# A change to a kernel

A Trainium2 kernel in raw Bass. Each change is traced through the code before it is run; then its result is given, and at the end why.

## The inputs

From the reference program:

~~~python
D_MODEL = 1024
BATCH = 1
SEQ = 512
DEPTH = 2
GRID_W = 64
CTX_LEN = 256
HEAD_DIM = 64
D_MIX = D_MODEL
W_SC = D_MIX // 4
W_CF = D_MIX // 4
W_GA = D_MIX // 4
W_WA = D_MIX - W_SC - W_CF - W_GA
N_HEADS_GA = W_GA // HEAD_DIM
N_KV_GA = N_HEADS_GA // 2
N_HEADS_WA = W_WA // HEAD_DIM
N_KV_WA = N_HEADS_WA // 2
SC_WIDTH = 3
CF_WIDTH = 31
WINDOW = 128
BLOCK = 128
ROPE_THETA = 10000.0
N_GROUPS = 4
N_PER_GROUP = 8
N_EXPERTS = N_GROUPS * N_PER_GROUP
TOP_K = 2
D_EXPERT = D_MODEL // 2
MOE_BLOCK = 128
NORM_EPS = 1e-6
NEG = -1e30
PROJ_SIZES = (W_SC, W_SC, W_SC, 2 * W_CF,
              W_GA, N_KV_GA * HEAD_DIM, N_KV_GA * HEAD_DIM,
              W_WA, N_KV_WA * HEAD_DIM, N_KV_WA * HEAD_DIM)
D_IN = sum(PROJ_SIZES)
kernel_name = 'hybrid_head_group_flow_block'
_drawn_inputs = setup_inputs
def setup_inputs(seed: int = 0) -> dict:
    key = jax.random.key(seed)
    ks = iter(jax.random.split(key, 27))
    L, D = DEPTH, D_MODEL
    def nrm(shape, scale):
        return jax.random.normal(next(ks), shape, jnp.float32) * scale
    def gain(shape):
        return 1.0 + nrm(shape, 0.05)
    return {
        'x': nrm((BATCH, SEQ, D), 1.0),
        'c': nrm((BATCH, D), 1.0),
        'ctx': nrm((BATCH, CTX_LEN, D), 1.0),
        'c_ctx': nrm((D,), 1.0),
        'mod_w': nrm((L, D, 6 * D), 0.5 * D ** -0.5),
        'mod_b': nrm((L, 6 * D), 0.02),
        'norm1_g': gain((L, D)),
        'norm2_g': gain((L, D)),
        'w_in': nrm((L, D, D_IN), D ** -0.5),
        'conv_a_w': nrm((L, SC_WIDTH, W_SC), SC_WIDTH ** -0.5),
        'conv_b_w': nrm((L, CF_WIDTH, W_CF), CF_WIDTH ** -0.5),
        'conv_b_b': nrm((L, W_CF), 0.02),
        'ln_b_g': gain((L, W_CF)),
        'ln_b_b': nrm((L, W_CF), 0.02),
        'qn_c_g': gain((L, HEAD_DIM)),
        'kn_c_g': gain((L, HEAD_DIM)),
        'qn_d_g': gain((L, HEAD_DIM)),
        'kn_d_g': gain((L, HEAD_DIM)),
        'sink_d': nrm((L, N_HEADS_WA), 0.5),
        'w_out': nrm((L, D_MIX, D), D_MIX ** -0.5),
        'rg_w': nrm((L, D, N_GROUPS), D ** -0.5),
        'rg_b': nrm((L, N_GROUPS), 0.01),
        're_w': nrm((L, D, N_EXPERTS), D ** -0.5),
        're_b': nrm((L, N_EXPERTS), 0.01),
        'e_gate': nrm((L, N_EXPERTS, D, D_EXPERT), D ** -0.5),
        'e_up': nrm((L, N_EXPERTS, D, D_EXPERT), D ** -0.5),
        'e_down': nrm((L, N_EXPERTS, D_EXPERT, D), D_EXPERT ** -0.5),
    }
def setup_inputs(seed=0):
    import zlib
    import numpy as np
    out = dict(_drawn_inputs(seed))
    spreads = {}
    factors = {'ctx': 2.824,
     'conv_b_b': 7.803,
     'ln_b_g': 5.269,
     'ln_b_b': 8.0,
     'qn_c_g': 8.0,
     'kn_c_g': 8.0,
     'qn_d_g': 8.0,
     'kn_d_g': 8.0,
     'sink_d': 8.0,
     'rg_b': 52.759,
     're_b': 6.211}
    for name, (base, spread) in spreads.items():
        noise = np.random.default_rng([zlib.crc32(name.encode()), seed]).standard_normal(out[name].shape)
        drawn = base * np.exp(spread * noise) if base else spread * noise
        out[name] = __import__('jax').numpy.asarray(drawn.astype(out[name].dtype))
    for name, factor in factors.items():
        out[name] = (out[name] * factor).astype(out[name].dtype)
    return out
~~~

## The kernel

This version passes the check below. Parts that the changes do not touch are left out, as marked.

~~~python
from contextlib import ExitStack
import concourse.bass as bass
from concourse import mybir
F32 = mybir.dt.float32
I32 = mybir.dt.int32
U32 = mybir.dt.uint32
ACT = mybir.ActivationFunctionType
ALU = mybir.AluOpType
AX = mybir.AxisListType
P = 128
D = 1024
KD = D // P
# ... lines 13 to 15 left out
XT, CT = S // P, C // P
NT = XT + CT
TOK = S + C
HD = 64
# ... lines 20 to 22 left out
NE = NG * NPG
DE = 512
B = 64
MAXB = NE + 2 * TOK // B
# ... lines 27 to 33 left out
for _name, _width in (("ident", P), ("ones", P), ("before", P), ("mask_prev", P), ("mask_next", P),
                      ("cos", XT * HD), ("sin", XT * HD), ("slot", 2 * B), ("limit", 2 * TOK // B // 2),
# ... lines 36 to 48 left out
SLOT = 4096
# ... lines 50 to 69 left out
def chunk_of(layer, step):
# ... lines 71 to 73 left out
    if kind == "conv":
        first = 768 if n >= 6 else 512 if n >= 4 else 0
        return "w_in", layer, first, 256 if first == 512 else 512
# ... lines 77 to 80 left out
        if chunk_of(layer, step) not in chunks:
# ... lines 82 to 100 left out
    before = sum(chunks_in(m, slot) + pieces_in(m, slot) for m in range(layer))
# ... lines 102 to 105 left out
def hybrid_flow_block(nc, x, ctx_tokens, conditions, consts, smalls, rows, w_mod, w_in, w_out, w_router,
                      e_gate, e_up, e_down, out):
    stack = ExitStack()
    with stack:
# ... lines 110 to 116 left out
        y_dram = [nc.dram_tensor(f"y_dram{l}", ((2 * (TOK, S)[l] + B) * 2, D // 2), F32, kind="Internal").ap() for l in range(DEPTH)]
        mod_part = [nc.dram_tensor(f"mod_part{l}", (4, 2, 4 * D), F32, kind="Internal").ap() for l in range(DEPTH)]
        mod_vec = [nc.dram_tensor(f"mod_vec{l}", (2, 4 * D), F32, kind="Internal").ap() for l in range(DEPTH)]
        ring = sb("ring", [P, SLOTS, SLOT])
        xres = sb("xres", [P, NT, D])
        r1 = sb("r1", [P, 6144])
        r2 = sb("r2", [P, 6144])
        r3 = sb("r3", [P, 6144])
        const = sb("const", [P, N_CONST])
        small = sb("small", [P, DEPTH, N_SMALL])
        row = sb("row", [P, DEPTH, N_ROW])
        cond = sb("cond", [P, KD, 32])
        mod_row = sb("mod_row", [P, 512])
        mod = sb("mod", [P, DEPTH, 2 * KD, 2])
        mod_in = sb("mod_in", [P, 256])
        amp = sb("amp", [P, 2, KD])
        ssq = sb("ssq", [P, NT])
        rstd = sb("rstd", [P, NT])
        ln_rstd = sb("ln_rstd", [P, NT])
        qk_sum = sb("qk_sum", [P, 8])
        qk_std = sb("qk_std", [P, 8])
        qk_rstd = sb("qk_rstd", [P, 8])
        inverse = mod_row[:, 0:2 * P].rearrange("p (b n) -> p b n", b=2)
        inv_rows = mod_row[:, 2 * P:3 * P]
        stat = sb("stat", [P, 4, 4])
        nsink = sb("nsink", [P, DEPTH, 4])
        router_w = sb("router_w", [P, KD, NG + NE])
        h1T = r1[:, :].rearrange("p (i k t) -> p i k t", i=NT, k=KD)
        kT_pad = r1[:, 0:3072].rearrange("p (g kv t) -> p g kv t", g=2, kv=2)
        prob = r1[:, 3072:4608].rearrange("p (b n) -> p b n", b=2)
        probT = r1[:, 4608:6144].rearrange("p (b n) -> p b n", b=2)
        h2T = r1[:, 0:2048].rearrange("p (b k t) -> p b k t", b=2, k=KD)
        h2_tok = r1[:, 2048:4096].rearrange("p (b n) -> p b n", b=2)
        scratch = r1[:, 4096:5120].rearrange("p (b n) -> p b n", b=2)
        catT = r2[:, :].rearrange("p (k t) -> p k t", k=8)
        glu_w = 15 + S + 15 + C + 15
        glu = r2[:, 3072:3072 + 2 * glu_w].rearrange("p (i t) -> p i t", i=2)
# ... lines 154 to 160 stand in the diff
        hid = r2[:, 5376:5632]
        hidT = r2[:, 5632:5888].rearrange("p (j h t) -> p j h t", j=2, h=2)
        y_rows = r3[:, 4608:5120]
        xn = r3[:, :].rearrange("p (i n) -> p i n", i=NT)
        v_tok = r3[:, 0:1536].rearrange("p (i n) -> p i n", i=NT)
        qT = r3[:, 1536:4608].rearrange("p (i t) -> p i t", i=4)
        kT = r3[:, 4608:6144].rearrange("p (i t) -> p i t", i=2)
        cx_w = 1 + S + 1 + C + 1
        cx = r3[:, 1536:1536 + 2 * cx_w].rearrange("p (i t) -> p i t", i=2)
        conv_a = r3[:, 4608:6144].rearrange("p (i t) -> p i t", i=2)
        g1_b = r3[:, 0:2048].rearrange("p (j n) -> p j n", j=2)
        amp2_b = r3[:, 2048:4096].rearrange("p (j n) -> p j n", j=2)
        sh2_b = r3[:, 4096:6144].rearrange("p (j n) -> p j n", j=2)
        g2_rows = r1[:, 4096:5120].rearrange("p (j n) -> p j n", j=2)
        g2_block = r1[:, 5120:5632]
        y_pair = [v.rearrange("p (c n) -> p c n", c=2) for v in (
            r1[:, 0:2048], r1[:, 2048:4096], r2[:, 0:2048], r2[:, 2048:4096], r2[:, 4096:6144], r3[:, 4096:6144])]
        def part(first, *dims):
# ... lines 179 to 185 stand in the diff
                v = v.rearrange("p (a b c) -> p a b c", a=dims[0], b=dims[1])
            return v
        def cst(name):
            a, n = CONST[name]
            return const[:, a:a + n]
        def sml(layer, name):
            a, n = SMALL[name]
            return small[:, layer, a:a + n]
        ident, ones = cst("ident"), cst("ones")
        blk_table = sb("blk_table", [1, NE + 1], I32)
        list_gather = sb("list_gather", [P, MAXB + 2], U32)
        list_scatter = sb("list_scatter", [P, MAXB + 1], U32)
        list_context = sb("list_context", [P, MAXB + 1])
        idx_gather = sb("idx_gather", [P, 1], U32)
        idx_scatter = sb("idx_scatter", [P, 1], U32)
        gates = sb("gates", [P, 2, NT])
        ps = stack.enter_context(nc.psum_tensor("ps", [P, 8, 512], F32))
        ps_flat = ps[:, :, :].rearrange("p b n -> p (b n)")
        consts_in = sem("consts_in")
        latents_in, context_in = sem("latents_in"), sem("context_in")
        slot_in = [sem(f"slot_in{s}_") for s in range(HELD * len(KINDS))]
        vec = sem("vector_step")
        act_step = sem("scalar_step")
        cond_ready = sem("cond_ready")
        mod_psum = sems("mod_psum")
        mod_rows, mod_turned, mod_ready = sem("mod_rows"), sem("mod_turned"), sem("mod_ready")
        xn_ready = sem("xn_ready")
        rms_std = sems("rms_std")
        h1_psum, h1_act, h1_vec = sem("h1_psum"), sem("h1_act"), sem("h1_vec")
        conv_psum, conv_act, conv_mul = sems("conv_psum"), sem("conv_act"), sem("conv_mul")
        pads_ready = sem("pads_ready")
        qkv_psum, qk_square, qk_sums, qk_stds = sem("qkv_psum"), sem("qk_square"), sem("qk_sums"), sem("qk_stds")
        qk_scaled, qk_ready, qkT_psum, qkT_ready = sem("qk_scaled"), sem("qk_ready"), sem("qkT_psum"), sem("qkT_ready")
        conv_done, ln_psum, ln_centred, ln_sq = sems("conv_done"), sem("ln_psum"), sem("ln_centred"), sem("ln_sq")
        ln_stds, ln_rstds, ln_done = sems("ln_stds"), sems("ln_rstds"), sems("ln_done")
        s_psum, neg_max, exp_done, sink_exp = sems("s_psum"), sems("neg_max"), sems("exp_done"), sems("sink_exp")
# ... lines 222 to 229 left out
        h2_ready, h2_stored = sems("h2_ready"), sems("h2_stored")
# ... lines 231 to 233 left out
        chosen, rank_psum, onehots, list_psum, route_done = (sems("chosen"), sems("rank_psum"), sems("onehots"),
                                                             sems("list_psum"), sems("route_done"))
        idx_copied, gathered, scattered = sems("idx_copied"), sems("gathered"), sems("scattered")
# ... lines 237 to 246 left out
        def tiles_of(layer):
            return NT if layer == 0 else XT
# ... lines 249 to 256 left out
        def early_tiles(layer):
            return tiles_of(layer) - 2
        def units_of(layer):
            return [(i, g, kv, r) for i in range(tiles_of(layer)) for g in range(2) for kv in range(2) for r in range(2)]
# ... lines 261 to 287 left out
        def slot_ap(slot):
            return ring[:, slot, :] if slot < SLOTS else late_slots[slot - SLOTS]
# ... lines 290 to 292 left out
        def _(sp):
            sp.dma_start(const[:, :], consts).then_inc(consts_in, 16)
            sp.dma_start(small[:, :, :], smalls.rearrange("l p n -> p l n")).then_inc(consts_in, 16)
            sp.dma_start(cond[:, :, :], conditions).then_inc(consts_in, 16)
            for layer in range(DEPTH):
                sp.dma_start(row[:, layer, :], rows[layer].partition_broadcast(P)).then_inc(consts_in, 16)
            matrices = {"mod": w_mod, "w_in": w_in, "w_out": w_out}
            def used(layer, j):
# ... lines 301 to 306 left out
                return out_psum[m], tiles_of(m) * (a // 512 + 1)
            def load_chunk(layer, j):
# ... lines 309 to 311 left out
                sp.dma_start(ring[:, slot, 0:KD * width], src).then_inc(slot_in[slot], 16)
            experts_of = {"gate": e_gate, "up": e_up, "down": e_down}
            def load_piece(layer, kind, third, e):
                src = experts_of[kind][layer, bass.ds(e, 1), :, :].rearrange("o p n -> p (o n)")
                slot = piece_slot(layer, kind, third)
                sp.dma_start(slot_ap(slot), src).then_inc(slot_in[slot], 16)
            def reload(layer, third, e):
                end = blocks_up_to(e - HELD)
                sp.wait_ge(gate_psum[layer], end)
                load_piece(layer, "gate", third, e)
                sp.wait_ge(up_psum[layer], end)
                load_piece(layer, "up", third, e)
                sp.wait_ge(y_psum[layer], end)
                load_piece(layer, "down", third, e)
            def broadcasts(layer, first, end, signal):
                done = bc_ready[signal][layer]
                for b in range(first, end):
                    n, dst, j = bc_list(layer)[b]
                    src = mod_vec[layer][j:j + 1, n * D:(n + 1) * D]
                    if dst is g2_rows:
                        sp.dma_start(dst[0:HD, j, :], src[:, 0:512].partition_broadcast(HD)).then_inc(done, 16)
                        sp.dma_start(dst[HD:P, j, :], src[:, 512:D].partition_broadcast(HD)).then_inc(done, 16)
                    else:
                        sp.dma_start(dst[:, j, :], src.partition_broadcast(P)).then_inc(done, 16)
            def blocks_up_to(e):
                return sp.value_load(blk_table[0:1, bass.ds(e + 1, 1)], min_val=1, max_val=MAXB)
            for layer in range(DEPTH):
                n_chunks = len(CHUNKS[layer])
                for j in range(n_chunks):
                    if j >= SLOTS:
                        sp.wait_ge(*used(layer, j - SLOTS))
                    elif layer:
                        kind, third = PIECES[j]
                        if kind == "gate":
                            end = blocks_up_to(NE // HELD * HELD + third)
                        sp.wait_ge({"gate": gate_psum, "up": up_psum, "down": y_psum}[kind][layer - 1], end)
                        if j == 1:
                            for i in range(tiles_of(layer - 1)):
                                sp.wait_ge(y_loaded[i], 16 * layer)
                    load_chunk(layer, j)
                tiles = tiles_of(layer)
                for n, (kind, third) in enumerate(PIECES):
                    if n < SLOTS:
                        sp.wait_ge(*used(layer, n_chunks + n - SLOTS))
# ... lines 356 to 366 stand in the diff
                        sp.wait_ge(o_psum[layer], len(units_of(layer)) // 2)
                        broadcasts(layer, 0, bc_before(layer, "sh2"), "g1")
                        broadcasts(layer, bc_before(layer, "sh2"), bc_before(layer, "g2"), "norm2")
# ... lines 370 to 375 stand in the diff
                for third in range(NE % HELD):
                    reload(layer, third, NE // HELD * HELD + third)
        @block.tensor
        def _(pe):
            def wait_chunk(layer, j):
                pe.wait_ge(slot_in[chunk_slot(layer, j)], 16 * chunk_turn(layer, j))
            def mod_sums(n):
                wait_chunk(0, chunk_index(0, ("mod", n)))
                if n >= 2:
                    pe.wait_ge(mod_rows, n - 1 if n <= MOD_CONV else n)
                w = chunk_ap(0, chunk_index(0, ("mod", n)))
                for k in range(2):
                    for g in range(4):
                        mm = pe.matmul(ps[32 * g:32 * g + 32, mod_bank(n), :], cond[:, 2 * g + k, :], w[:, 2 * g + k, :],
                                       start=(k == 0), stop=(k == 1), tile_position=(0, 32 * g))
                mm.then_inc(mod_psum[n // 12], 1)
            def mod_turn(n):
                pe.wait_ge(mod_rows, n + 1)
                for t in range(4):
                    at = 8 * turned_before(n) + 2 * t
                    mm = pe.matmul(ps[:, turned_bank(n), at:at + 2], mod_row[:, t * P:(t + 1) * P], cst("select"),
                                   start=True, stop=True)
                mm.then_inc(mod_turned, 1)
            def h1_transposes(layer, first, end):
                for i in range(first, end):
                    pe.wait_ge(xn_ready, NT * layer + i + 1)
                    if i >= 2:
                        pe.wait_ge(h1_act, h1_count(layer, False) + i - 1)
                        pe.wait_ge(h1_vec, h1_count(layer, True) + i - 1)
                    for k in range(KD):
                        at = i % 2 * 1024 + k * P
                        mm = pe.transpose(ps_flat[:, at:at + P], xn[:, i, k * P:(k + 1) * P], ident)
                    mm.then_inc(h1_psum, 1)
            def h1_slice_ready(k):
                if k in H1_BY_VECTOR:
                    pe.wait_ge(h1_vec, NT + H1_BY_VECTOR.index(k) + 1)
                else:
                    pe.wait_ge(h1_act, NT + H1_BY_SCALAR.index(k) + 1)
            def conv_projection(layer, ct):
                _, _, first, _ = chunk_of(layer, ("conv", ct))
# ... lines 416 to 425 left out
                col = ct * P - first
                for j, t0, tn in streams_of(layer):
                    for k in range(KD):
                        if layer == 0 and at == 0 and j == 0:
                            h1_slice_ready(k)
                        mm = pe.matmul(ps[:, (ct % 2) * 2 + j, 0:tn], w[:, k, col:col + P],
                                       h1T[:, t0 // P:(t0 + tn) // P, k, :], start=(k == 0), stop=(k == KD - 1))
                mm.then_inc(conv_psum[layer], 1)
# ... lines 434 to 444 left out
            def qkv_projection(layer, u):
# ... lines 446 to 457 left out
                for k in range(KD):
                    mm = pe.matmul(ps[:, 4 + u % 2, c0:512], h1T[:, i, k, :], chunk_ap(layer, n)[:, k, c0:512],
                                   start=(k == 0), stop=(k == KD - 1))
                mm.then_inc(qkv_psum, 1)
                if u >= (1 + QKV_AHEAD if layer else 1):
                    qk_transposes(layer, u - 1)
            def ln_sums(layer, which):
                if which == 0:
                    pe.wait_ge(conv_done[layer], 2 * len(streams_of(layer)))
                else:
                    pe.wait_ge(ln_sq, 2 * layer + 2)
                    for t in range(tiles_of(layer)):
                        for i in range(2):
                            mm = pe.matmul(ps[:, 2, t:t + 1], square[:, i, t * P:(t + 1) * P], ones[:, 0:1],
                                           start=(i == 0), stop=(i == 1))
                    mm.then_inc(ln_psum, 1)
                    return
                for j, t0, tn in streams_of(layer):
                    for i in range(2):
                        mm = pe.matmul(ps[:, 2 + j, 0:tn], ones, catT[:, 2 + i, t0:t0 + tn], start=(i == 0), stop=(i == 1))
                mm.then_inc(ln_psum, 1)
            def ln_spread(layer):
                pe.wait_ge(ln_rstds[layer], 1)
                for t in range(tiles_of(layer)):
                    mm = pe.transpose(ps_flat[:, 1024 + t * P:1024 + (t + 1) * P],
                                      ln_rstd[:, t:t + 1].to_broadcast([P, P]), ident)
                mm.then_inc(ln_psum, 1)
# ... lines 485 to 504 left out
            def attend(layer, u, unit, last_pT):
                i, group, kv, r = unit
                a, b = key_tiles(layer, group, i)
                tiles = list(range(a, b)) + list(range(XT, NT))
# ... lines 509 to 512 left out
                for n in range(len(tiles)):
                    at = 512 - w + n * P
                    mm = pe.transpose(ps_flat[:, 2048 + at:2048 + at + P], prob[:, u % 2, at:at + P], ident)
                mm.then_inc(pT_psum[layer], 1)
            def weigh(layer, pair, unit):
                i, group, kv, _ = unit
                a, b = key_tiles(layer, group, i)
                tiles = list(range(a, b)) + list(range(XT, NT))
# ... lines 521 to 524 left out
                for n, t in enumerate(tiles):
                    at = 512 - w + n * P
                    for r in range(2):
                        mm = pe.matmul(ps[r * HD:(r + 1) * HD, 6 + pair % 2, 0:P],
                                       v_tok[:, t, group * P + kv * HD:group * P + (kv + 1) * HD],
                                       probT[:, r, at:at + P], start=(n == 0), stop=(n == len(tiles) - 1),
# ... lines 531 to 555 left out
            def h2_transposes(layer, i):
                pe.wait_ge(h2_ready[layer], i + 1)
                if i >= 1:
                    pe.wait_ge(h2T_ready[layer], i)
                for k in range(KD):
                    mm = pe.transpose(ps_flat[:, 2048 + k * P:2048 + (k + 1) * P], h2_tok[:, i % 2, k * P:(k + 1) * P], ident)
                mm.then_inc(h2T_psum[layer], 1)
            def logits(layer, i):
# ... lines 564 to 566 left out
                for k in range(KD):
                    mm = pe.matmul(ps[:, 6 if i < early_tiles(layer) else 7, i * 36:(i + 1) * 36], h2T[:, i % 2, k, :], router_w[:, k, :],
                                   start=(k == 0), stop=(k == KD - 1))
                mm.then_inc(logit_psum[layer], 1)
            def out_projection(layer):
                tiles = tiles_of(layer)
                n0 = [c[0] for c in CHUNKS[layer]].index("w_out")
                for u in range(2 * tiles):
                    c, i = divmod(u, tiles)
                    if i == 0:
                        wait_chunk(layer, n0 + c)
                    if u < 2:
                        pe.wait_ge(ln_done[layer], 2)
                    else:
                        pe.wait_ge(out_read[layer], u - 1)
                    w = chunk_ap(layer, n0 + c)
                    for k in range(8):
                        mm = pe.matmul(ps[:, u % 2, :], catT[:, k, i * P:(i + 1) * P], w[:, k, :],
                                       start=(k == 0), stop=(k == 7))
                    mm.then_inc(out_psum[layer], 1)
                    if c == 1 and i >= 1:
                        h2_transposes(layer, i - 1)
                    if c == 1 and i >= 2:
                        logits(layer, i - 2)
                logits(layer, tiles - 2)
                h2_transposes(layer, tiles - 1)
                logits(layer, tiles - 1)
            def ranks(layer):
                tiles = tiles_of(layer)
                picked = part(0, NT, NE)
                earlier = part(1354, NT, NE)
                total = part(1546, NE)
                early = early_tiles(layer)
                for n, (a, b) in enumerate(((0, early), (early, tiles))):
                    pe.wait_ge(chosen[layer], n + 1)
                    pe.matmul(ps[:, 0, a * NE:b * NE], cst("before"), picked[:, a:b, :], start=True, stop=False)
                    pe.matmul(ps[:, 0, a * NE:b * NE], ones, earlier[:, a:b, :], start=False, stop=True)
                pe.matmul(ps[:, 1, 0:NE], ones, total, start=True, stop=True).then_inc(rank_psum[layer], 1)
            def lists(layer):
# ... lines 606 to 612 stand in the diff
                def in_transpose(j):
                    return pe.transpose(ps[:, 4, j * P:(j + 1) * P], xg[:, j * P:(j + 1) * P], ident)
                def in_transposes():
                    for j in range(3):
                        in_transpose(j)
                    in_transpose(3).then_inc(xgT_psum[layer], 1)
                def side_by_side(bank, width, x, w, k, first, last):
                    for g in range(2):
                        mm = pe.matmul(ps[g * B:(g + 1) * B, bank, 0:width], x, w[:, k, g * width:(g + 1) * width],
                                       start=(k == first), stop=(k == last), tile_position=(0, g * B))
                    return mm
                def weights_in(kind, third, turn):
                    first = 16 * piece_turn(layer, kind, third)
                    pe.wait_ge(slot_in[piece_slot(layer, kind, third)], first + 16 * turn)
                def expert(third, turn):
                    gate, up, down = [piece_ap(layer, kind, third) for kind in KINDS]
                    e = HELD * turn + third
                    first = pe.value_load(blk_table[0:1, bass.ds(e, 1)], min_val=0, max_val=MAXB)
                    end = pe.value_load(blk_table[0:1, bass.ds(e + 1, 1)], min_val=1, max_val=MAXB)
                    with pe.Fori(first, end) as q:
                        pe.wait_ge(xgT_ready[layer], q + 1)
                        weights_in("gate", third, turn)
                        for k in range(KD):
                            mm = side_by_side(0, DE // 2, xgT[:, k % 4, k // 4, :], gate, k, 0, KD - 1)
                        mm.then_inc(gate_psum[layer], 1)
                        weights_in("up", third, turn)
                        for k in range(KD):
                            mm = side_by_side(1, DE // 2, xgT[:, k % 4, k // 4, :], up, k, 0, KD - 1)
                        mm.then_inc(up_psum[layer], 1)
                        pe.wait_ge(gathered[layer], 16 * q + 32)
                        for j in range(3):
                            in_transpose(j)
                        for j in range(2):
                            pe.wait_ge(hid_ready[layer], 2 * q + j + 1)
                            pe.transpose(ps[:, 2 + 3 * j, 0:P], hid[:, j * P:(j + 1) * P], ident).then_inc(hidT_psum[layer], 1)
                            if j == 0:
# ... lines 649 to 655 left out
                        for k in (1, 3):
                            mm = side_by_side(3, D // 2, hidT[:, 1, k // 2, :], down, k, 0, 3)
                        mm.then_inc(y_psum[layer], 1)
                pe.wait_ge(gathered[layer], 16)
# ... lines 660 to 667 left out
            for layer in range(DEPTH):
# ... lines 669 to 706 left out
                pe.wait_ge(route_done[layer], 1)
                experts(layer)
        @block.vector
        def _(ve):
# ... lines 711 to 722 left out
            def mod_copy(layer, first, end, n, turned):
                ve.wait_ge(mod_turned, turned)
                bias = sml(layer, "mod_b")[:, 4 * first:4 * end].unsqueeze(2).to_broadcast([P, 4 * (end - first), 2])
                at = 8 * (4 * layer + first)
                nc.vector.tensor_tensor(mod[:, layer, 4 * first:4 * end, :],
                                        ps[:, n, at:at + 8 * (end - first)].rearrange("p (t j) -> p t j", j=2), bias,
# ... lines 729 to 916 left out
            def ln_root(layer):
                t = tiles_of(layer)
                ve.wait_ge(ln_stds[layer], 1)
                nc.vector.reciprocal(ln_rstd[:, 0:t], ln_rstd[:, 0:t]).then_inc(ln_rstds[layer], 1)
            def ln_scale(layer):
                n = tiles_of(layer) * P
# ... lines 923 to 974 left out
            def residual(layer, u):
                tiles = tiles_of(layer)
                c, i = divmod(u, tiles)
# ... lines 978 to 987 left out
            def norm2(layer, i):
# ... lines 989 to 997 left out
                own(nc.vector.scalar_tensor_tensor(out=h2_tok[:, i % 2, :], in0=xres[:, i, :], scalar=rstd[:, i:i + 1],
                                                   in1=amp2_b[:, j, :], op0=ALU.mult, op1=ALU.mult))
                settle()
                nc.vector.tensor_tensor(h2_tok[:, i % 2, :], h2_tok[:, i % 2, :], sh2_b[:, j, :],
                                        ALU.add).then_inc(h2_ready[layer], 1)
            def route_parts(layer):
                t = tiles_of(layer)
                return {"logit": part(192, NT, NG + NE), "tmp": part(408, NT, NE), "one": (part(600, NT, NE), part(792, NT, NE)),
                        "g_one": part(984, NT, NG), "g_tmp": part(1008, NT, NG), "best": part(1032, NT),
                        "index": part(1038, NT), "top": (part(1044, NT), part(1050, NT)), "ask": part(1062, NT, NG + 1),
                        "picked": part(0, NT, NE), "earlier": part(1354, NT, NE), "total": part(1546, NE)}
            def choose(layer, a, b):
                parts = route_parts(layer)
                picked, logit, tmp, ask = [parts[v][:, a:b, :] for v in ("picked", "logit", "tmp", "ask")]
                g_one, g_tmp = parts["g_one"][:, a:b, :], parts["g_tmp"][:, a:b, :]
                one = [v[:, a:b, :] for v in parts["one"]]
                best, index = parts["best"][:, a:b], parts["index"][:, a:b]
                top = [v[:, a:b] for v in parts["top"]]
                earlier, total = parts["earlier"], parts["total"]
                glog = logit[:, :, 0:NG]
                elog = logit[:, :, NG:NG + NE]
                t = b - a
                def wide(v, n):
                    return v.unsqueeze(2).to_broadcast([P, t, n])
                def over_tiles(v, n):
                    return v.unsqueeze(1).to_broadcast([P, t, n])
                def first_best(values, names, n, best_, hot, work):
                    own(nc.vector.tensor_reduce(best_, values, AX.X, ALU.max))
                    settle()
                    own(nc.vector.tensor_tensor(work, values, wide(best_, n), ALU.is_equal))
                    settle()
                    own(nc.vector.tensor_scalar(work, work, -1000.0, 1000.0, ALU.mult, ALU.add))
                    settle()
                    own(nc.vector.tensor_tensor(work, work, over_tiles(names, n), ALU.add))
                    settle()
                    own(nc.vector.tensor_reduce(index, work, AX.X, ALU.min))
# ... lines 1034 to 1039 stand in the diff
                settle()
                first_best(glog, cst("slot")[:, 0:NG], NG, best, g_one, g_tmp)
                own(nc.vector.tensor_tensor(ask[:, :, 0:NG], glog, wide(best, NG), ALU.subtract))
                own(nc.vector.tensor_scalar(g_one, g_one, -1.0, -NEG, ALU.add, ALU.mult))
                settle()
                for i in range(t):
                    own(nc.vector.tensor_tensor(elog[:, i, :].rearrange("p (g e) -> p g e", g=NG),
                                                elog[:, i, :].rearrange("p (g e) -> p g e", g=NG),
                                                g_one[:, i, :].unsqueeze(2).to_broadcast([P, NG, NPG]), ALU.add))
                settle()
                first_best(elog, cst("slot")[:, 0:NE], NE, top[0], one[0], tmp)
                own(nc.vector.tensor_scalar(tmp, one[0], NEG, None, ALU.mult))
                settle()
                own(nc.vector.tensor_tensor(elog, elog, tmp, ALU.add))
                settle()
                first_best(elog, cst("slot")[:, 0:NE], NE, top[1], one[1], tmp)
                own(nc.vector.tensor_tensor(picked, one[0], one[1], ALU.add))
                settle()
                if a == 0:
                    own(nc.vector.memset(earlier[:, 0, :], 0.0))
                    settle()
                for i in range(a, b - 1 if a else b):
                    own(nc.vector.tensor_tensor(earlier[:, i + 1, :], earlier[:, i, :], parts["picked"][:, i, :], ALU.add))
                    settle()
                if a:
                    own(nc.vector.tensor_tensor(total, earlier[:, b - 1, :], parts["picked"][:, b - 1, :], ALU.add))
                nc.vector.tensor_tensor(ask[:, :, NG:NG + 1], top[1].unsqueeze(2), top[0].unsqueeze(2),
                                        ALU.subtract).then_inc(chosen[layer], 1)
            def route(layer):
                t = tiles_of(layer)
                parts = route_parts(layer)
                best = part(1032, NT)[:, 0:t]
                p_grp = part(1056, NT)[:, 0:t]
                answer = part(1092, NT, NG + 1)[:, 0:t, :]
                rank = part(1130, NT, NE)[:, 0:t, :]
                sizes = part(1322, NE).bitcast(I32)
                blocks = part(1738, NE)
                ends = part(1770, NE)
                starts = part(1802, NE)
                zeros = part(1834, NE)
                dest = part(1870, 2, NT)[:, :, 0:t]
                dest_q = part(1882, 2, NT)[:, :, 0:t]
                dest_r = part(1894, 2, NT)[:, :, 0:t]
# ... lines 1083 to 1093 stand in the diff
                    own(nc.vector.tensor_scalar(value[:, c, :], cst("token")[:, 0:t], float(c * t * P), None, ALU.add))
                ve.wait_ge(rank_psum[layer], 1)
                own(nc.vector.tensor_scalar(sizes, ps[:, 1, 0:NE], 1.0, float(B - 1), ALU.max, ALU.add))
                settle()
                own(nc.vector.tensor_scalar(sizes, sizes, 6, None, ALU.arith_shift_right))
                settle()
                own(nc.vector.tensor_copy(blocks, sizes))
                settle()
                own(nc.vector.tensor_tensor_scan(ends, blocks, zeros, 0.0, ALU.add, ALU.add))
                settle()
                own(nc.vector.tensor_tensor(starts, ends, blocks, ALU.subtract))
                settle()
                own(nc.vector.scalar_tensor_tensor(out=rank, in0=starts.unsqueeze(1).to_broadcast([P, t, NE]), scalar=float(B),
                                                   in1=ps[:, 0, 0:t * NE].rearrange("p (i n) -> p i n", n=NE),
                                                   op0=ALU.mult, op1=ALU.add))
                settle()
                own(nc.vector.tensor_tensor(spread, both, rank.unsqueeze(1).to_broadcast([P, 2, t, NE]), ALU.mult))
                settle()
                own(nc.vector.tensor_reduce(dest, spread, AX.X, ALU.add))
                settle()
                own(nc.vector.tensor_copy(int_a, dest))
                settle()
                own(nc.vector.tensor_scalar(int_b, int_a, 6, None, ALU.arith_shift_right))
                own(nc.vector.tensor_scalar(int_a, int_a, B - 1, None, ALU.bitwise_and))
                settle()
                own(nc.vector.tensor_copy(dest_q, int_b))
                own(nc.vector.tensor_copy(dest_r, int_a))
                settle()
                for a in range(2 * t):
                    c, i = divmod(a, t)
                    own(nc.vector.tensor_scalar(hot_r[:, a, :], cst("slot"), dest_r[:, c, i:i + 1], None, ALU.is_equal))
                    nc.vector.tensor_scalar(hot_q[:, a, :], cst("slot")[:, 0:B], dest_q[:, c, i:i + 1], value[:, c, i:i + 1],
                                            ALU.is_equal, ALU.mult).then_inc(onehots[layer], 1)
                own(nc.vector.tensor_copy(blk_table[0:1, 0:NE], starts[0:1, :]))
                own(nc.vector.tensor_copy(blk_table[0:1, NE:NE + 1], ends[0:1, NE - 1:NE]))
                ve.wait_ge(route_exp[layer], 1)
                own(nc.vector.tensor_reduce(p_grp, answer[:, :, 0:NG], AX.X, ALU.add))
                own(nc.vector.tensor_scalar(best.unsqueeze(2), answer[:, :, NG:NG + 1], 1.0, None, ALU.add))
                settle()
                own(nc.vector.tensor_tensor(best, best, p_grp, ALU.mult))
                settle()
                own(nc.vector.reciprocal(gates[:, 0, 0:t], best))
# ... lines 1136 to 1144 stand in the diff
                settle()
                own(nc.vector.scalar_tensor_tensor(out=twice, in0=ps[:, 2, 0:B], scalar=2.0, in1=empty, op0=ALU.mult, op1=ALU.add))
                settle()
                own(nc.vector.scalar_tensor_tensor(out=list_gather[:, 0:MAXB + 2], in0=twice[:, 0:MAXB + 2], scalar=half2[:, 0:1],
                                                   in1=second[:, 0:MAXB + 2], op0=ALU.add, op1=ALU.add))
                nc.vector.tensor_scalar(list_scatter[:, 0:MAXB + 1], twice[:, 0:MAXB + 1], half2[:, 0:1], None,
                                        ALU.add).then_inc(route_done[layer], 1)
                if layer == 0:
                    own(nc.vector.tensor_tensor(empty, twice, second, ALU.add))
                    settle()
                    own(nc.vector.tensor_scalar(list_context[:, 0:MAXB + 1], empty[:, 0:MAXB + 1], float(2 * S + 2), None, ALU.is_ge))
                settle()
            def experts(layer):
                blocks = ve.value_load(blk_table[0:1, NE:NE + 1], min_val=1, max_val=MAXB)
                def turn_in():
                    nc.vector.tensor_copy(xgT[:, :, :, :].rearrange("p j h t -> p (j h t)"),
                                          ps[:, 4, :]).then_inc(xgT_ready[layer], 1)
                def product(q):
                    ve.wait_ge(silu_ready[layer], q + 1)
                    ve.wait_ge(up_psum[layer], q + 1)
                    for j in range(2):
                        nc.vector.tensor_tensor(hid[:, j * P:(j + 1) * P], silu[:, j * P:(j + 1) * P],
                                                ps[:, 1, j * P:(j + 1) * P], ALU.mult).then_inc(hid_ready[layer], 1)
                    ve.wait_ge(hidT_psum[layer], 2 * q + 1)
                    nc.vector.tensor_copy(hidT[:, 0, :, :].rearrange("p h t -> p (h t)"),
                                          ps[:, 2, 0:P]).then_inc(hidT_ready[layer], 1)
                    ve.wait_ge(xgT_psum[layer], q + 2)
                    turn_in()
                def weighted(q):
                    if layer == 0:
                        nc.vector.tensor_copy(qk_sum[:, 0:1], list_context[:, bass.ds(q, 1)]).then_inc(g2_ready[layer], 1)
                        ve.wait_ge(g2_ready[layer], 2 * q + 1)
                        nc.vector.scalar_tensor_tensor(out=g2_block, in0=g2_rows[:, 1, :], scalar=qk_sum[:, 0:1],
                                                       in1=g2_rows[:, 0, :], op0=ALU.mult, op1=ALU.add).then_inc(g2_ready[layer], 1)
                        ve.wait_ge(g2_ready[layer], 2 * q + 2)
                def rows_out(q):
# ... lines 1181 to 1207 left out
            for layer in range(DEPTH):
# ... lines 1209 to 1242 left out
                tiles = tiles_of(layer)
                for u in range(2 * tiles):
                    if u > tiles:
                        norm2(layer, u - tiles - 1)
                    residual(layer, u)
                norm2(layer, tiles - 1)
                choose(layer, 0, early_tiles(layer))
                choose(layer, early_tiles(layer), tiles)
                route(layer)
                experts(layer)
                if layer == DEPTH - 1:
                    for i in range(tiles):
                        combine(layer, i)
        @block.scalar
        def _(ac):
# ... lines 1258 to 1312 left out
            def conv_copies(layer, tiles):
                for ct in tiles:
# ... lines 1315 to 1349 left out
            def ln_roots(layer):
                t = tiles_of(layer)
# ... lines 1352 to 1404 left out
            def norm2(layer, i):
                tiles = tiles_of(layer)
                ac.wait_ge(x_mid[layer], tiles + i + 1)
# ... lines 1408 to 1418 left out
            def experts(layer):
                ac.wait_ge(route_done[layer], 1)
# ... lines 1421 to 1434 left out
                rows = 4 * tiles_of(layer) * P
                ac.wait_ge(consts_in, 80)
                ac.wait_ge(scattered[layer], 16 * blocks)
                ac.wait_ge(gathered[layer], 16 * blocks + 32)
                ac.wait_ge(xgT_ready[layer], blocks + 1)
                for i in range(tiles_of(layer)):
# ... lines 1441 to 1444 left out
            for layer in range(DEPTH):
# ... lines 1446 to 1476 left out
                tiles = tiles_of(layer)
                for i in range(tiles):
# ... lines 1479 to 1481 left out
                store_h2T(layer, tiles - 1)
                ac.wait_ge(chosen[layer], 2)
                nc.scalar.activation(part(1092, NT, NG + 1)[:, 0:tiles, :], part(1062, NT, NG + 1)[:, 0:tiles, :],
# ... lines 1485 to 1487 left out
        def _(po):
# ... lines 1489 to 1497 left out
            for layer in range(DEPTH):
                tiles = tiles_of(layer)
                if layer:
                    po.wait_ge(logit_psum[layer - 1], tiles_of(layer - 1))
# ... lines 1502 to 1521 left out
                for i in range(tiles):
                    po.wait_ge(h2_ready[layer], i + 1)
# ... lines 1524 to 1527 left out
                po.wait_ge(route_done[layer], 1)
                def gather(q):
                    nc.gpsimd.tensor_copy(idx_gather[:, :], list_gather[:, bass.ds(q, 1)]).then_inc(idx_copied[layer], 1)
                def gather_go():
                    po.indirect_dma_start(out=xg, out_offset=None, in_=h2_dram[layer],
                                          in_offset=bass.IndirectOffsetOnAxis(ap=idx_gather[:, 0:1], axis=0),
                                          bounds_check=2 * tiles * P - 1, oob_is_err=False).then_inc(gathered[layer], 16)
                def scatter(q):
                    nc.gpsimd.tensor_copy(idx_scatter[:, :], list_scatter[:, bass.ds(q, 1)]).then_inc(idx_copied[layer], 1)
                def scatter_go():
                    po.indirect_dma_start(out=y_dram[layer], in_=y_rows, in_offset=None,
                                          out_offset=bass.IndirectOffsetOnAxis(ap=idx_scatter[:, 0:1], axis=0),
                                          bounds_check=4 * tiles * P - 1, oob_is_err=False).then_inc(scattered[layer], 16)
# ... lines 1541 to 1569 left out
                po.wait_ge(gathered[layer], count_in)
                if layer == DEPTH - 1:
                    for i in range(tiles):
# ... lines 1573 to 1575 left out
def shape_constants():
# ... lines 1577 to 1597 left out
    put("slot", np.arange(2 * B) % B)
    put("limit", B * np.arange(CONST["limit"][1]))
    put("token", p + P * np.arange(NT) + 1)
    put("slot_row", p % B)
    put("half", p // B)
# ... lines 1603 to 1623 left out
    for layer in range(DEPTH):
# ... lines 1625 to 1654 left out
~~~

## The check

Each version is built for the chip and then run in the instruction-level simulator with its race detector on. The run must end, and the outputs must be finite and agree with the reference within bounds. A version can fail by a data race, a semaphore race, a deadlock, NaN or inf, wrong values, a read of memory that it has not written, or a refusal by the build. The simulator fills memory that was never written with NaN and refuses most reads of bytes that still belong to an earlier tile. The race detector takes semaphore waits and drains, with what follows from them, as order. Queue order serves between TensorE's matmuls and transposes, except in the row-tile case below; on another engine it does not order a compute instruction's write after an earlier compute instruction's read, whatever the distance. It also counts as data races, when nothing orders them, two engines on one PSUM bank and 32-partition quadrant, reads included; two matmuls from different row tiles of one tiling mode into one bank and quadrant; and two Pool instructions in which different Q7 cores both read or both write the same 16 partitions, the cores being counted from each operand's start partition. A wait on an engine's compute instruction covers its earlier compute instructions. Most reads of SBUF or PSUM bytes last written under another tensor's name are refused, padding included.

## Change 1, to the kernel above

~~~diff
--- before.py
+++ after.py
@@ -154,7 +154,11 @@
         square = r2[:, 3072:3072 + 1536].rearrange("p (i t) -> p i t", i=2)
         qk = r2[:, 4704:5088]
         qk_tmp = r2[:, 5088:5472]
-        late_slots = [r2[:, 0:SLOT], r1[:, 0:SLOT], r3[:, 0:SLOT]]
+        late_slots = [r2[:, 0:SLOT], r3[:, 0:SLOT], r1[:, 0:SLOT]]
+        hot_r = r2[:, 4608:6144].rearrange("p (a r) -> p a r", a=2 * NT)
+        hot_q = r1[:, 5120:5888].rearrange("p (a q) -> p a q", a=2 * NT)
+        spread_all = r2[:, 4608:4608 + 2 * NT * NE].rearrange("p (c i n) -> p c i n", c=2, i=NT)
+        list_tmp = r1[:, 5888:5888 + 3 * B + 1]
         xg = r2[:, 4096:4608]
         xgT = r2[:, 4608:5120].rearrange("p (j h t) -> p j h t", j=4, h=2)
         silu = r2[:, 5120:5376]
@@ -179,7 +183,7 @@
             n = 1
             for d in dims:
                 n *= d
-            v = r3[:, first:first + n]
+            v = r3[:, 4096 + first:4096 + first + n]
             if len(dims) == 2:
                 v = v.rearrange("p (a b) -> p a b", a=dims[0])
             if len(dims) == 3:
@@ -356,11 +360,10 @@
                     elif n == SLOTS:
                         sp.wait_ge(out_psum[layer], 2 * tiles)
                     elif n == SLOTS + 1:
+                        sp.wait_ge(h2_ready[layer], tiles)
+                    else:
                         sp.wait_ge(logit_psum[layer], tiles)
                         sp.wait_ge(h2_stored[layer], 16 * tiles)
-                    else:
-                        sp.wait_ge(route_done[layer], 1)
-                        sp.wait_ge(gathered[layer], 16)
                     load_piece(layer, kind, third, third)
                     if n == 3:
                         sp.wait_ge(mod_vec_ready, 16 * (layer + 1))
@@ -370,6 +373,7 @@
                     if n == SLOTS:
                         sp.wait_ge(x_mid[layer], 2 * tiles)
                         broadcasts(layer, bc_before(layer, "g2"), len(bc_list(layer)), "g2")
+                sp.wait_ge(route_done[layer], 1)
                 with sp.Fori(1, NE // HELD) as turn:
                     for third in range(HELD):
                         reload(layer, third, HELD * turn + third)
@@ -606,7 +610,7 @@
                 n = 2 * tiles_of(layer)
                 for a in range(n):
                     pe.wait_ge(onehots[layer], a + 1)
-                    mm = pe.matmul(ps[:, 2, 0:B], part(2048, 12, 2 * B)[:, a, :], part(3584, 12, B)[:, a, :],
+                    mm = pe.matmul(ps[:, 2, 0:B], hot_r[:, a, :], hot_q[:, a, :],
                                    start=(a == 0), stop=(a == n - 1))
                 mm.then_inc(list_psum[layer], 1)
             def experts(layer):
@@ -1034,6 +1038,7 @@
                     settle()
                     own(nc.vector.tensor_tensor(hot, wide(index, n), over_tiles(names, n), ALU.is_equal))
                     settle()
+                ve.wait_ge(h2_ready[layer], tiles_of(layer))
                 ve.wait_ge(logit_psum[layer], b)
                 own(nc.vector.tensor_tensor(logit, ps[:, 6 if a == 0 else 7, a * 36:b * 36].rearrange("p (i n) -> p i n", n=36),
                                             over_tiles(row[:, layer, 4 * HD + 4:N_ROW], NG + NE), ALU.add))
@@ -1083,11 +1088,9 @@
                 int_a = part(1906, 2, NT).bitcast(I32)[:, :, 0:t]
                 int_b = part(1918, 2, NT).bitcast(I32)[:, :, 0:t]
                 value = part(1930, 2, NT)[:, :, 0:t]
-                hot_r = part(2048, 12, 2 * B)
-                hot_q = part(3584, 12, B)
                 both = part(600, 2, NT, NE)[:, :, 0:t, :]
-                spread = part(2048, 2, NT, NE)[:, :, 0:t, :]
-                half2 = part(4544, 1)
+                spread = spread_all[:, :, 0:t, :]
+                half2 = list_tmp[:, 3 * B:3 * B + 1]
                 own(nc.vector.memset(zeros, 0.0))
                 own(nc.vector.tensor_scalar(half2, cst("half"), -2.0, None, ALU.add))
                 for c in range(2):
@@ -1136,9 +1139,9 @@
                 settle()
                 own(nc.vector.tensor_tensor(gates[:, 1, 0:t].unsqueeze(2), gates[:, 0, 0:t].unsqueeze(2),
                                             answer[:, :, NG:NG + 1], ALU.mult))
-                empty = part(4352, B)
-                second = part(4416, B)
-                twice = part(4480, B)
+                empty = list_tmp[:, 0:B]
+                second = list_tmp[:, B:2 * B]
+                twice = list_tmp[:, 2 * B:3 * B]
                 ve.wait_ge(list_psum[layer], 1)
                 own(nc.vector.tensor_scalar(empty, ps[:, 2, 0:B], 0.0, 16384.0, ALU.is_equal, ALU.mult))
                 own(nc.vector.tensor_scalar(second, ps[:, 2, 0:B], float(t * P + 1), float(-2 * t * P), ALU.is_ge, ALU.mult))
~~~

### Trace

1. The hunks, in the diff's order.
- `late_slots`: the second and third late slots swap. Slot SLOTS+1 becomes r3[0:4096] and slot SLOTS+2 becomes r1[0:4096]. New views: `hot_r` r2[4608:6144], `hot_q` r1[5120:5888], `spread_all` r2[4608:4992], `list_tmp` r1[5888:6081].
- `part`: the base in r3 moves up by 4096.
- SP load order: the SLOTS+1 piece waits on `h2_ready`, and the last piece waits on `logit_psum` and `h2_stored`. The waits on `route_done` and `gathered` leave that branch.
- SP: `route_done` is now waited on just before the `Fori`.
- `lists`: the operands become `hot_r` and `hot_q`.
- `choose`: a wait on `h2_ready[layer]` is added.
- `route`: `hot_r`, `hot_q`, `spread`, `half2`, `empty`, `second` and `twice` move to the new views.

2. Sizes. With S=512 and C=256, XT=4, CT=2 and NT=6. `hot_r` is 12*128 = 1536, which ends at 6144 exactly. `hot_q` is 12*64 = 768, ending at 5888. `list_tmp` is 3*64+1 = 193, ending at 6081. `spread_all` is 2*6*32 = 384. The highest printed `part` is `value`, 1930+12 = 1942, so it ends at r3 column 6038. MAXB = 32+1536/64 = 56, so `twice[:, 0:MAXB + 2]` uses 58 of 64 columns. All fit, and no allocation grows. The operands stay fp32 in SBUF and start at partition 0, so none has a new legality problem.

3. Does the r3[0:4096] load overwrite live data? Those columns hold `g1_b` (0:2048) and `amp2_b` (2048:4096). `amp2_b` is read in `norm2`, just before the add that carries `.then_inc(h2_ready[layer], 1)`. The last trip is `norm2(layer, tiles - 1)`, after every `residual`. At `h2_ready` = 6 (4 in layer 1) all these Vector instructions are covered, since a wait covers an engine's earlier ones. The broadcast DMAs were complete before Vector read them. The older `v_tok` and `qT` readers precede the `o_psum` and later waits. The router's parts no longer lie below 4096, so this load needs no `route_done`. Closed by the `h2_ready` wait.

4. Does the r1[0:4096] load keep its guard? It holds `h2T` (0:2048) and `h2_tok` (2048:4096). `logit_psum` = tiles covers the TensorE transposes of `h2_tok` and the logits reads of `h2T`, and through them the writers. `h2_stored` = 16*tiles covers the stores. Both waits moved with the buffer from the SLOTS+1 branch to the else branch. The bodies of `piece_ap` and `piece_slot` are left out; the printed `slot_ap` resolves the slot through `late_slots`, so the loader follows the swap.

5. Do router parts now hit `sh2_b`, r3[4096:6144]? They do share bytes: `logit` becomes r3[4288:4504]. The last reader of `sh2_b` is the `norm2` add on Vector. Vector queue order would not order a write after that read, but `ve.wait_ge(h2_ready[layer], tiles_of(layer))` precedes the first write to `logit`. The increments come from `norm2` calls issued earlier on the same engine: 6 in layer 0, 4 in layer 1, matching the target. It neither hangs nor admits another increment. In the second `choose` call it is already satisfied.

6. Do parts collide with `y_rows`, r3[4608:5120]? That is part columns 512 to 1024: the end of `tmp`, `one`, `g_one`, and most of `g_tmp`. Their last reads, `both` in the `spread` multiply included, are Vector instructions before `route_done`. An expert block's output needs `y_psum`, and TensorE enters `experts(layer)` only after `pe.wait_ge(route_done[layer], 1)`. TensorE's own reads are `picked` r3[4096:4288], `earlier` from 5450 and `total` from 5642, outside `y_rows`. Scalar reads 5158 onward and writes `answer` from 5188, with Vector waiting on `route_exp` before using it. No overlap is left open. The `y_pair` view at r3[4096:6144] is used for combining, after the scatters.

7. `hot_r` and `spread` against `catT`, `xgT`, `silu`, `hid` and `hidT` in r2. The last `catT` reader is `out_projection`. Vector waited on `logit_psum` to the last tile, and the final logits matmul follows every projection in TensorE's stream. `spread` is reduced into `dest` and settled before the `hot_r` writes. TensorE reads `hot_r[:, a, :]` after `onehots` a+1: first trip 1, a middle trip 7, last trip 12 (8 in layer 1). Vector waits on `list_psum` before `route_done`, so the later `turn_in`, the `silu` writes and the `hid` writes all follow those reads. The gather writes `xg` r2[4096:4608], which is disjoint, and the late r2 slot ends at 4096.

8. `hot_q` and `list_tmp` in r1. Earlier holders are `h1T` and `probT`, whose TensorE readers precede the output projection, so `logit_psum` orders them. `g2_rows` r1[4096:5120] is filled by DMA around this time, but `hot_q` starts at 5120. Is `g2_block` r1[5120:5632] a conflict? It is written in `weighted`, after `list_psum`, so the `hot_q` reads are finished. `list_tmp` starts at 5888, beyond it. The layer 0 instructions after `route_done` that read `twice` and `second` therefore touch bytes that no expert code printed here writes. `h1T` overwrites them in layer 1, after later Vector work signalled through `xn_ready`.

9. Is every new byte written before it is read? `half2` is written at the start of `route`. `spread` is sliced to t tiles. `hot_r` and `hot_q` are written whole for each a. `empty`, `second` and `twice` are written before their sums. `lists` runs only n = 2*t trips. The names belong to the same r1, r2 and r3 tensors as before.

10. What did the removed SP waits protect? `blocks_up_to` reads `blk_table`, and `sp.wait_ge(route_done[layer], 1)` still precedes the `Fori`. The wait on `gathered` 16 has no matching buffer: r3[0:4096] is neither source nor destination of a gather. TensorE keeps its own `pe.wait_ge(gathered[layer], 16)`. The first `reload` takes e = 3, so it waits on the counts through expert 0. Each block count is at least 1 by `ALU.max`, so the previous fill of that slot has been consumed before its semaphore rises again.

11. Could the earlier SP load wait in a cycle? `h2_ready` needs the norm2 broadcasts, issued at n == 3, before slot SLOTS+1. The g2 broadcasts at n == SLOTS wait only on `x_mid`. `logit_psum` and `h2_stored` depend on TensorE and Pool, neither of which needs the late weights for those steps. `route_done` needs no SP action after it. The order is acyclic.

12. Weighing. Every overlap examined has an ordering wait, and values and trip counts are unchanged. The riskiest access is the first router write over `sh2_b`; it is closed by the added `h2_ready` wait in `choose`. The remaining doubt is an unseen use of `part` or of the reused r1 and r2 columns in the lines left out. The forecast is that the version passes.

Verdict before the run: it passes the check (chance of passing: 88 in 100).

### Result

The version passed the check. It also gave the right result on a Trainium2 chip.

## Why change 1 passed

A near version read memory that it had not written, or went out of bounds:

~~~text
RuntimeError: Attempt to read data for sbuf tensor blk_table (id: 28) accessed memory that's uninitialized
~~~

From that version to this one:

~~~diff
--- before.py
+++ after.py
@@ -374,4 +374,5 @@
                         sp.wait_ge(x_mid[layer], 2 * tiles)
                         broadcasts(layer, bc_before(layer, "g2"), len(bc_list(layer)), "g2")
+                sp.wait_ge(route_done[layer], 1)
                 with sp.Fori(1, NE // HELD) as turn:
                     for third in range(HELD):
@@ -1038,4 +1039,5 @@
                     own(nc.vector.tensor_tensor(hot, wide(index, n), over_tiles(names, n), ALU.is_equal))
                     settle()
+                ve.wait_ge(h2_ready[layer], tiles_of(layer))
                 ve.wait_ge(logit_psum[layer], b)
                 own(nc.vector.tensor_tensor(logit, ps[:, 6 if a == 0 else 7, a * 36:b * 36].rearrange("p (i n) -> p i n", n=36),
~~~

The easiest thing to break was SP's read of `blk_table`. `reload` begins with `end = blocks_up_to(e - HELD)`, a `value_load` from `blk_table`, before any of its own waits. Vector writes that table only in `route`, by `own(nc.vector.tensor_copy(blk_table[0:1, 0:NE], starts[0:1, :]))` and the copy of `ends` after it. Both precede the increment of `route_done`.

In the kernel before the change, the `else` branch of the piece loop held `sp.wait_ge(route_done[layer], 1)`, so SP reached the `Fori` only after the table existed. The change drops that wait, because the late loads no longer touch router data, and puts it directly before `with sp.Fori(1, NE // HELD) as turn:`.

The near version lacks that line. Its message, an uninitialized read of `blk_table`, fits this SP load; the engine is likely, since the message does not name it. The deciding rule is the check's: memory must be written before it is read.

The near version also lacks `ve.wait_ge(h2_ready[layer], tiles_of(layer))`. That line orders the `norm2` adds that read `sh2_b` before `choose` writes r3 from 4096 up. What its absence alone does was not run.

The trace in hindsight. The forecast was right. Step 10 decided it: `blocks_up_to` reads `blk_table`, and the `route_done` wait still precedes the `Fori`. Step 12 named the `sh2_b` overwrite of step 5 as riskiest; the shown failure concerns step 10's read, which was closed too.

Recounted: `logit` r3[4288:4504], `earlier` from 5450, `total` from 5642, `hot_r` ending at 6144, `list_tmp` at 6081, and 12 then 8 trips in `lists`.

Step 10's "e = 3" rests on `HELD`, which is left out; step 4 says `piece_ap` and `piece_slot` are unseen. The pass settles, for the simulated run, step 12's doubt about unseen uses of the moved columns.

To carry over. When a wait is moved or dropped with a buffer it guarded, list what else it protected, such as a later `value_load` of a table on the same engine, and check that a wait on the table's writer still stands before that load.
